# A change to a kernel

A Trainium2 kernel in raw Bass. Each change is traced through the code before it is run; then its result is given, and at the end why.

## The inputs

From the reference program:

~~~python
D_MODEL = 2048
BATCH = 1
SEQ = 1024
DEPTH = 1
DEC_BATCH = 8
DEC_SEQ = 16
PAST_LEN = 256
CHUNK = 64
EPS = 1e-6
HEADS_A = 8
KV_HEADS_A = 2
GROUP_A = HEADS_A // KV_HEADS_A
HEAD_DIM_A = 128
IDX_HEADS = 16
IDX_DIM = 64
TOPK_MAX = 256
Q_BLOCK = 128
HEADS_B = 8
DK_B = 128
DV_B = 128
CONV_W = 4
WIDTH_A = HEADS_A * HEAD_DIM_A
KV_WIDTH_A = KV_HEADS_A * HEAD_DIM_A
WIDTH_B = HEADS_B * DV_B
QKV_B = HEADS_B * (2 * DK_B + DV_B)
D_MIX = WIDTH_A + WIDTH_B
PROJ_SIZES = (WIDTH_A, KV_WIDTH_A, KV_WIDTH_A, WIDTH_A, IDX_HEADS * IDX_DIM, IDX_DIM, IDX_HEADS,
              QKV_B, WIDTH_B, HEADS_B, HEADS_B)
PROJ_TOTAL = sum(PROJ_SIZES)
IDX_SCALE = (IDX_HEADS * IDX_DIM) ** -0.5
kernel_name = 'dsa_gated_deltanet_parallel_stream'
_drawn_inputs = setup_inputs
def setup_inputs(seed: int = 0) -> dict:
    key = jax.random.key(seed)
    ks = jax.random.split(key, 16)
    f32 = jnp.float32
    x_prompt = jax.random.normal(ks[0], (BATCH, SEQ, D_MODEL), f32)
    x_sample = jax.random.normal(ks[1], (DEC_BATCH, DEC_SEQ, D_MODEL), f32)
    cache_k = jax.random.normal(ks[2], (DEPTH, DEC_BATCH, PAST_LEN, KV_HEADS_A, HEAD_DIM_A), f32)
    cache_v = jax.random.normal(ks[3], (DEPTH, DEC_BATCH, PAST_LEN, KV_HEADS_A, HEAD_DIM_A), f32)
    cache_idx_k = jax.random.normal(ks[4], (DEPTH, DEC_BATCH, PAST_LEN, IDX_DIM), f32)
    state_conv = jax.random.normal(ks[5], (DEPTH, DEC_BATCH, CONV_W - 1, QKV_B), f32)
    state_delta = 0.1 * jax.random.normal(ks[6], (DEPTH, DEC_BATCH, HEADS_B, DK_B, DV_B), f32)
    norm_w = 1.0 + 0.01 * jax.random.normal(ks[7], (DEPTH, D_MODEL), f32)
    w_in = jax.random.normal(ks[8], (DEPTH, D_MODEL, PROJ_TOTAL), f32) * (D_MODEL ** -0.5)
    conv_w = jax.random.normal(ks[9], (DEPTH, CONV_W, QKV_B), f32) * (CONV_W ** -0.5)
    a_log = jnp.log(jax.random.uniform(ks[10], (DEPTH, HEADS_B), f32, 1.0, 16.0))
    dt = jnp.exp(jax.random.uniform(ks[11], (DEPTH, HEADS_B), f32, jnp.log(1e-3), jnp.log(1e-1)))
    dt_bias = dt + jnp.log(-jnp.expm1(-dt))
    gnorm_w = 1.0 + 0.01 * jax.random.normal(ks[12], (DEPTH, DV_B), f32)
    w_out = jax.random.normal(ks[13], (DEPTH, D_MIX, D_MODEL), f32) * (D_MIX ** -0.5)
    final_norm_w = 1.0 + 0.01 * jax.random.normal(ks[14], (D_MODEL,), f32)
    return {'x_prompt': x_prompt, 'x_sample': x_sample, 'cache_k': cache_k, 'cache_v': cache_v,
            'cache_idx_k': cache_idx_k, 'state_conv': state_conv, 'state_delta': state_delta,
            'norm_w': norm_w, 'w_in': w_in, 'conv_w': conv_w, 'a_log': a_log, 'dt_bias': dt_bias,
            'gnorm_w': gnorm_w, 'w_out': w_out, 'final_norm_w': final_norm_w}
def setup_inputs(seed=0):
    import zlib
    import numpy as np
    out = dict(_drawn_inputs(seed))
    spreads = {}
    factors = {'norm_w': 3.025, 'gnorm_w': 8.0, 'final_norm_w': 5.557}
    for name, (base, spread) in spreads.items():
        noise = np.random.default_rng([zlib.crc32(name.encode()), seed]).standard_normal(out[name].shape)
        drawn = base * np.exp(spread * noise) if base else spread * noise
        out[name] = __import__('jax').numpy.asarray(drawn.astype(out[name].dtype))
    for name, factor in factors.items():
        out[name] = (out[name] * factor).astype(out[name].dtype)
    return out
~~~

## The kernel

This version passes the check below. Parts that the changes do not touch are left out, as marked.

~~~python
from contextlib import ExitStack
import concourse.bass as bass
from concourse import mybir
F32 = mybir.dt.float32
F32R = mybir.dt.float32r
BF16 = mybir.dt.bfloat16
ACT = mybir.ActivationFunctionType
ALU = mybir.AluOpType
AX_X = mybir.AxisListType.X
P = 128
D = 2048
KT = D // P
SEQ = 1024
DEC_B, DEC_T, PAST = 8, 16, 256
NT = SEQ // P
TILES = NT + 1
TOK = TILES * P
# ... lines 18 to 21 left out
GROUP = H // KV
HD = 128
IH, ID = 16, 64
PROMPT_TOP = 256
LS = PAST + DEC_T
SAMPLE_TOP = LS // 4
CONV = 4
C_Q, C_K, C_V, C_Z = 0, 1024, 1280, 1536
C_QI, C_KI, C_WI, C_B, C_ZB, C_AB = 2560, 3584, 3648, 3664, 6736, 7760
PROJ = 7776
# ... lines 32 to 39 left out
CK = KT // NCH
# ... lines 41 to 44 left out
def normalise_inputs(nc, io, hH, hL, ident):
    with ExitStack() as ctx:
        def sbt(name, shape, dt=F32):
            return ctx.enter_context(nc.sbuf_tensor(name, shape, dt))
# ... lines 49 to 52 left out
        SLOTS = 3
# ... lines 54 to 59 left out
        turned = [ctx.enter_context(nc.psum_tensor(f"turned{i}", [P, 4, P], F32)) for i in range(4)]
# ... lines 61 to 63 left out
        x_loaded = [sem(f"x_loaded{i}") for i in range(SLOTS)]
# ... lines 65 to 142 left out
def project_and_select(nc, io, scratch, hH, hL, ident, done_with):
    with ExitStack() as ctx:
        def sbt(name, shape, dt=F32):
            return ctx.enter_context(nc.sbuf_tensor(name, shape, dt))
# ... lines 147 to 150 left out
        proj, masks, smask = scratch["proj"], scratch["mask"], scratch["sample_mask"]
# ... lines 152 to 155 left out
        score = sbt("score", [P, SEQ])
# ... lines 157 to 182 left out
        turned, turned_out, new_k_stored = map(sem, ["turned", "turned_out", "new_k_stored"])
# ... lines 184 to 200 left out
        with nc.Block() as block:
# ... lines 202 to 323 left out
            def _(pe):
                pe.sem_inc(products, STEPS * CREDIT)
                def block_products(s, cols):
                    for c in range(NCH):
                        pe.wait_ge(low_ready, s * NCH + c + 1 + NCH * CREDIT)
                        for g in range(3):
                            if c == 0:
                                pe.wait_ge(evacuated, s * 3 + g + 1)
                            for k in range(CK):
                                kk = c * CK + k
                                tok = slice(g * G3, (g + 1) * G3)
# ... lines 335 to 377 left out
                def prompt_index(i, t):
                    pe.wait_ge(idx_loaded, 16 * (5 + DEC_B))
                    pe.wait_ge(q_loaded, 16 * i)
                    for u, (hd, c) in enumerate(RELS[t], rel_base[t]):
                        pe.wait_ge(relu_done, u - BANKS_REL + 1)
                        width = min(512, (t + 1) * P - c)
                        rows = slice(hd % 2 * ID, hd % 2 * ID + ID)
# ... lines 385 to 395 left out
            def _(dve):
                steps = [0]
# ... lines 398 to 445 left out
        self.sem, self.per = sem, per
# ... lines 447 to 454 left out
def prepare_heads(nc, io, scratch, keep, ident, done_with):
    with ExitStack() as ctx:
        def sbt(name, shape, dt=F32):
            return ctx.enter_context(nc.sbuf_tensor(name, shape, dt))
        def sem(name):
            return ctx.enter_context(nc.semaphore(name))
        proj = scratch["proj"]
# ... lines 462 to 471 left out
        loaded, tabled, built, stepped, acted, turned, moved, stored = map(
# ... lines 473 to 479 left out
        with nc.Block() as block:
# ... lines 481 to 538 left out
            def _(pe):
# ... lines 540 to 544 left out
                for t in range(TILES):
# ... lines 546 to 549 left out
                    last.then_inc(turned, 1)
# ... lines 551 to 557 left out
            def _(act):
# ... lines 559 to 564 left out
                for t in range(TILES):
                    act.wait_ge(turned, t + 2)
# ... lines 567 to 575 left out
            def _(dve):
# ... lines 577 to 582 left out
                dve.wait_ge(turned, 1)
# ... lines 584 to 606 left out
def weave(main, between):
    out, done = [], 0
    for i, step in enumerate(main):
        upto = (i + 1) * len(between) // len(main)
        out += [step] + between[done:upto]
        done = upto
    return out
def head_order(first, last):
    finish = [] if first else FINISH
    def score(t):
        return [("A_logits", t), ("A_bias", t), ("A_max", t), ("A_exp", t)]
# ... lines 618 to 640 stand in the diff
    for step, every in (("D_solve_sample", 0), ("D_sample_state", 2), ("D_sample_turn", 3), ("D_sample_new", 1), ("D_sample_out", 2)):
        s += every
        levels.insert(levels.index(("D_level", s)), (step, 0))
    order += levels
    rest = ([] if last else [("N_done", 0)]) + score(4)
    for t in range(4, NT):
        rest += attend(t, t + 1 < NT)
    rest += [("A_turn_o", NT - 1)]
    if not last:
        k = len(rest) * 3 // 4
# ... lines 651 to 657 stand in the diff
PAIRS5 = [(0, 2), (2, 4), (4, 6), (6, 8), (8, 9)]
LEVEL_STEPS = [(m, g) for m in range(1, LEVELS) for g in range(5) if g < 4 or m < SAMPLE_LEVELS]
LAG = 2
NORMS = [("N_squares", 0), ("N_sum", 0), ("N_sum", 1), ("N_norms", 0), ("N_unit", 0), ("N_unit", 1)]
PREPARE = [("N_rows", 1), ("N_tails", 0)] + [("N_tap", n) for n in range(3)] + [("N_conv", i) for i in range(9)] \
    + [("N_silu", n) for n in range(3)] + [("N_turn", t) for t in range(TILES)] + NORMS
FINISH = [("P_norms", 0)] + [("P_out", g) for g in range(3)]
def run_heads(nc, io, scratch, keep, ident):
    with ExitStack() as ctx:
        def sbt(name, shape, dt=F32):
            return ctx.enter_context(nc.sbuf_tensor(name, shape, dt))
        def signal(name, per):
            return Signal(ctx.enter_context(nc.semaphore(name)), per)
        proj, mix = scratch["proj"], scratch["mix"]
# ... lines 672 to 681 left out
        qkT = sbt("qkT", [P, TILES, 2, P])
# ... lines 683 to 695 left out
        uw = sbt("uw", [P, TILES, 2, P])
        S = sbt("S", [P, P])
        Ss = sbt("Ss", [P, DEC_B, P])
        vn = sbt("vn", [P, P])
        vn_sample = sbt("vn_sample", [P, P])
# ... lines 701 to 706 stand in the diff
        qk_sq = y[:, 0:2, :].rearrange("p n (t c) -> p t n c", t=TILES)
        lg = [sbt(f"lg{i}", [P, SEQ]) for i in range(2)]
        PT = [sbt(f"PT{i}", [P, NT, P]) for i in range(2)]
        am = sbt("am", [P, NT, 4])
# ... lines 711 to 718 stand in the diff
            ("rows_turned", 1), ("rows_ready", 1), ("pads_ready", 1), ("taps", 6), ("convolved", 18), ("silued", 3)))
        tails_ready, tails_turned, tails_out, nat_turned, nat_ready = (signal(n, k) for n, k in (
            ("tails_ready", 2), ("tails_turned", 1), ("tails_out", 1), ("nat_turned", TILES), ("nat_ready", TILES)))
        gates_cur, squares, norms, rooted, scaled, kv_scaled = (signal(n, k) for n, k in (
            ("gates_cur", 1), ("squares", 1), ("norms", 6), ("rooted", 1), ("scaled", 2), ("kv_scaled", 3)))
        qk_turned, qk_ready, cum_done, diff_ready, decay_ready, last_ready = (signal(n, k) for n, k in (
            ("qk_turned", 5), ("qk_ready", 5), ("cum_done", TILES), ("diff_ready", 2 * TILES), ("decay_ready", TILES), ("last_ready", TILES)))
        NS = len(LEVEL_STEPS)
        gram_done, a_ready, level_ready, b0_turned, tu_first = (signal(n, k) for n, k in (
            ("gram_done", TILES), ("a_ready", 2 * TILES), ("level_ready", 3 * LEVELS), ("b0_turned", 3), ("tu_first", 6)))
        wt_done, wt_ready, z_done, tu_ready = (signal(n, NS) for n in ("wt_done", "wt_ready", "z_done", "tu_ready"))
# ... lines 730 to 736 stand in the diff
            ("o_squares", TILES), ("o_norms", 2), ("o_rooted", 1), ("o_scaled", 1), ("o_turned", 3), ("zb_silu", 1), ("mixb_ready", 3)))
        PARTS = [(t, q) for t in range(NT) for q in range(0, t + 1, 4)]
        za_silu, lg_done, lg_ready, max_ready, bias_ready, exp_ready = (signal(n, k) for n, k in (
            ("za_silu", 1), ("lg_done", NT), ("lg_ready", NT), ("max_ready", NT + 1), ("bias_ready", NT), ("exp_ready", NT)))
        p_turned, p_ready = signal("p_turned", len(PARTS)), signal("p_ready", len(PARTS))
        pv_done, inv_ready, on_ready, on_turned, mixa_ready = (signal(n, NT) for n in ("pv_done", "inv_ready", "on_ready", "on_turned", "mixa_ready"))
        zeros_ready = ctx.enter_context(nc.semaphore("zeros_ready"))
        at = [sum((k + 1) * P for k in range(t)) for t in range(NT)]
        def wait(eng, sig, h, k):
            eng.wait_ge(sig.sem, sig.now(h, k))
        def wait_before(eng, sig, h, k):
            eng.wait_ge(sig.sem, sig.before(h, k))
        def part(t, q):
            return PARTS.index((t, q)) + 1
        def quad(b):
            return big[:, b, :].rearrange("p (t c) -> p t c", t=4)
        def run(order, steps, h):
            for name, k in order:
                if name in steps:
                    steps[name](h + {"N": 1, "P": -1}.get(name[0], 0), k)
        def over_heads(eng, steps):
            run(PREPARE, steps, -1)
            run(head_order(True, False), steps, 0)
            with eng.Fori(1, H - 1) as h:
                run(head_order(False, False), steps, h)
            run(head_order(False, True), steps, H - 1)
            run(FINISH, steps, H)
# ... lines 764 to 770 stand in the diff
                    sp.dma_start(conv_rows[0:3 * DEC_B, :, :], io["state_conv"].rearrange("a b j (n c) -> (a b j) n c", n=3)[:, :, bass.ds(h * P, P)]).then_inc(rows_loaded.sem, 16)
                    sp.dma_start(conv_rows[3 * DEC_B:ROWS, :, :], io["conv_w"].rearrange("a j (n c) -> (a j) n c", n=3)[:, :, bass.ds(h * P, P)]).then_inc(rows_loaded.sem, 16)
                    wait_before(sp, convolved, h, 18)
                    wait_before(sp, tails_ready, h, 2)
                    for n in range(3):
# ... lines 776 to 786 stand in the diff
                def load_state(h):
                    wait_before(sp, sm_stored, h, 16)
                    sp.dma_start(Ss[:, :, :], io["state_delta"].rearrange("a b h k v -> k (a h) b v")[:, bass.ds(h, 1), :, :].rearrange("k h b v -> k (h b) v")).then_inc(s_loaded.sem, 16)
                def store_tails(h):
                    wait(sp, tails_out, h, 1)
                    sp.dma_start(io["new_conv_prompt"].rearrange("a b j (n c) -> (a b j) n c", n=3)[:, :, bass.ds(h * P, P)], tailN[3 * DEC_B:, :, :]).then_inc(tail_stored.sem, 16)
                    sp.dma_start(io["new_conv_sample"].rearrange("a b j (n c) -> (a b j) n c", n=3)[:, :, bass.ds(h * P, P)], tailN[0:3 * DEC_B, :, :]).then_inc(tail_stored.sem, 16)
                def store(h):
                    wait(sp, sm_state, h, DEC_B)
                    sp.dma_start(io["new_delta_sample"].rearrange("a b h k v -> k (a h) b v")[:, bass.ds(h, 1), :, :].rearrange("k h b v -> k (h b) v"), Ss[:, :, :]).then_inc(sm_stored.sem, 16)
                def store_mixa(h):
                    wait(sp, mixa_ready, h, NT)
                    sp.dma_start(mix[bass.ds(h * P, P), 0:SEQ], mixA[:, :]).then_inc(mixa_stored.sem, 16)
                def store_state(h):
                    wait(sp, s_ready, h, NT)
                    sp.dma_start(io["new_delta_prompt"].rearrange("a b h k v -> k (a b h) v")[:, bass.ds(h, 1), :], S[:, :].unsqueeze(1)).then_inc(state_stored.sem, 16)
                def store_mixb(h):
                    wait(sp, mixb_ready, h, 3)
# ... lines 805 to 811 stand in the diff
                    load_state(h)
                    if not last:
                        store_tails(h + 1)
# ... lines 815 to 823 stand in the diff
                with sp.Fori(1, H - 2) as h:
                    store_mixb(h - 1)
# ... lines 826 to 831 left out
                for sig in (mixa_stored, mixb_stored, state_stored, sm_stored, tail_stored):
                    sp.wait_ge(sig.sem, sig.now(H - 1, sig.per))
            @block.gpsimd
            def _(pool):
                for sig in (kv_scaled, level_ready, sm_mask):
                    pool.sem_inc(sig.sem, sig.per)
# ... lines 838 to 858 left out
                def levels(h, s):
# ... lines 860 to 877 left out
            def _(act):
                for sig in (rows_ready, taps, silued, tails_ready, tails_out, nat_ready, squares, rooted, qk_ready, decay_ready, last_ready, wt_ready, uw_ready, uw_sample,
                            o1_ready, sm_out, o_squares, o_rooted, zb_silu, za_silu, exp_ready, p_ready):
                    act.sem_inc(sig.sem, sig.per)
                act.wait_ge(zeros_ready, 2)
                do = nc.scalar.activation
                copy = lambda out, in_, **kw: nc.scalar.activation(out, in_, ACT.Copy, **kw)
                def rows(h, _k):
                    wait(act, rows_turned, h, 1)
                    copy(cw[:, :, :], big[:, 5, 0:3 * P].rearrange("p (n c) -> p n c", n=3)[:, :, 0:ROWS]).then_inc(rows_ready.sem, 1)
                def tails(h, _k):
                    wait(act, x_loaded, h, 96)
                    wait_before(act, tails_turned, h, 1)
                    copy(tail[:, :, 0:3 * DEC_B].rearrange("p n (b j) -> p n b j", b=DEC_B), xsm[:, :, :, DEC_T:]).then_inc(tails_ready.sem, 1)
                    copy(tail[:, :, 3 * DEC_B:], xin[:, :, SEQ:]).then_inc(tails_ready.sem, 1)
                    wait(act, tails_turned, h, 1)
                    act.wait_ge(tail_stored.sem, tail_stored.before(h, 32))
                    copy(tailN[:, :, :], big[0:27, 5, 0:3 * P].rearrange("p (n c) -> p n c", n=3)).then_inc(tails_out.sem, 1)
                def tap(h, n):
# ... lines 897 to 900 left out
                    copy(y[:, n, 0:SEQ], xin[:, n, 0:SEQ], scale=w).then_inc(taps.sem, 1)
                    copy(y[:, n, SEQ:].rearrange("p (b t) -> p b t", b=DEC_B), xsm[:, n, :, 0:DEC_T], scale=w).then_inc(taps.sem, 1)
# ... lines 903 to 905 left out
                def natural(h, t):
# ... lines 907 to 909 left out
                    copy(nat[:, t, :, :], big[:, 5, 0:3 * P].rearrange("p (n c) -> p n c", n=3)).then_inc(nat_ready.sem, 1)
# ... lines 911 to 916 left out
                def qk_out(h, i):
                    k = min(2, TILES - 2 * i)
                    wait(act, qk_turned, h, i + 1)
                    copy(qkT[:, 2 * i:2 * i + k, :, :], quad(i % 2)[:, 0:2 * k, :].rearrange("p (t n) c -> p t n c", n=2)).then_inc(qk_ready.sem, 1)
                def decay(h, t):
# ... lines 922 to 928 left out
                    else:
                        do(egl[:, NT:], cum[:, 0:P].rearrange("p (b t) -> p b t", t=DEC_T)[:, :, DEC_T - 1], ACT.Exp).then_inc(last_ready.sem, 1)
                def level(h, s):
                    if s < NS:
                        lo, hi = PAIRS5[LEVEL_STEPS[s][1]]
                        wait(act, wt_done, h, s + 1)
                        if s > LAG:
# ... lines 936 to 942 stand in the diff
                    do(zb[:, :], zb[:, :], ACT.Silu).then_inc(zb_silu.sem, 1)
                def solve(h, t):
                    wait(act, uw_done, h, t + 1)
# ... lines 946 to 952 stand in the diff
                def sample_new(h, _k):
                    wait(act, sm_vn, h, 1)
                    wait_before(act, o_turned, h, 3)
                    copy(o[:, NT, :], big[:, 4, P:2 * P], scale=cur[:, G_EXP, NT:TILES]).then_inc(o1_ready.sem, 1)
                def state(h, t):
                    wait(act, oo_done, h, t + 1)
                    copy(o[:, t, :], big[:, 2 + t % 2, 0:P], scale=cur[:, G_EXP, t:t + 1]).then_inc(o1_ready.sem, 1)
                def square(h, t):
                    wait(act, o_ready, h, 1 if t == NT else t + 2)
                    if t == NT:
                        wait_before(act, mixb_stored, h, 16)
# ... lines 964 to 966 left out
                    do(osq[:, 3, :], osq[:, 2, :], ACT.Sqrt).then_inc(o_rooted.sem, 1)
                def exps(h, t):
# ... lines 969 to 987 stand in the diff
                            oo_done, sm_done, sm_back, sm_ds, o_turned, lg_done, p_turned, pv_done, on_turned):
                    pe.sem_inc(sig.sem, sig.per)
                def rows(h, at_start):
                    wait(pe, rows_loaded, h, 32)
                    if not at_start:
                        wait_before(pe, mixb_ready, h - 1, 3)
                    wait_before(pe, nat_ready, h, TILES)
                    for n in range(3):
                        last = pe.transpose(big[:, 5, n * P:(n + 1) * P], conv_rows[:, n, :], ident[:, :])
                    last.then_inc(rows_turned.sem, 1)
                def tails(h, _k):
                    wait(pe, tails_ready, h, 2)
                    wait(pe, rows_ready, h, 1)
                    for n in range(3):
                        last = pe.transpose(big[0:27, 5, n * P:(n + 1) * P], tail[:, n, :], ident[:, :])
                    last.then_inc(tails_turned.sem, 1)
                def natural(h, t):
# ... lines 1005 to 1009 left out
                    for n in range(3):
                        last = pe.transpose(big[:, 5, n * P:(n + 1) * P], y[:, n, t * P:(t + 1) * P], ident[:, :])
                    last.then_inc(nat_turned.sem, 1)
                def logits_of(kv):
# ... lines 1014 to 1020 stand in the diff
                        if t == 4:
                            wait(pe, o_ready, h, 1)
                        for c in range(0, w, 512):
                            e = min(512, w - c)
                            o_ = big[:, 4 + c // 512, 0:e]
                            pe.matmul(o_, K["identb"][:, :], K["mask"][:, at[t] + c:at[t] + c + e], start=True, stop=False)
# ... lines 1027 to 1044 stand in the diff
                        if t:
                            wait(pe, mixa_ready, h, t)
                        for kb in range(t + 1):
                            last = pe.matmul(big[:, 7, 0:P], PT[t % 2][:, kb, :], K["vN"][:, kb, kv, :], start=(kb == 0), stop=(kb == t))
                        last.then_inc(pv_done.sem, 1)
                    return values
                def turn_o(h, t):
                    wait(pe, on_ready, h, t + 1)
                    pe.transpose(big[:, 7, P:2 * P], oN[:, :], ident[:, :]).then_inc(on_turned.sem, 1)
                def qk_turn(h, i):
                    if i == 0:
# ... lines 1056 to 1058 left out
                        wait_before(pe, uw_ready, h, NT)
# ... lines 1060 to 1065 left out
                def decay(h, t):
# ... lines 1067 to 1076 left out
                    pe.matmul(big[:, t % 2, 0:2 * P], qkT[:, t, 1, :], qkT[:, t, :, :], start=True, stop=True).then_inc(gram_done.sem, 1)
# ... lines 1078 to 1118 left out
                def solve(h, t):
# ... lines 1120 to 1122 left out
                    else:
                        wait(pe, uw_ready, h, t)
                    pe.matmul(big[:, 1, 0:P], TU[:, t, 1, :], vb[:, t, :], start=True, stop=True)
                    pe.matmul(big[:, 1, P:2 * P], kbe[:, t, :], TU[:, t, 1, :], start=True, stop=True).then_inc(uw_done.sem, 1)
                def solve_sample(h, _k):
                    wait(pe, tu_ready, h, LEVEL_STEPS.index((SAMPLE_LEVELS - 1, 4)) + 1)
                    wait(pe, kv_scaled, h, 3)
                    wait(pe, lg_ready, h, 4)
                    wait(pe, mixa_ready, h, 4)
                    pe.matmul(big[:, 4, 0:P], TU[:, NT, 1, :], vb[:, NT, :], start=True, stop=True)
# ... lines 1133 to 1143 stand in the diff
                    pe.transpose(big[:, 4, 0:P], swq[:, 0, :], ident[:, :])
                    pe.transpose(big[:, 4, P:2 * P], swq[:, 1, :], ident[:, :]).then_inc(sm_back.sem, 1)
                def sample_out(h, _k):
                    wait(pe, sm_vn, h, 1)
                    wait(pe, o1_ready, h, 1)
                    pe.matmul(big[:, 4, 0:P], qkd[:, NT, :], vn_sample[:, :], start=True, stop=True).then_inc(sm_ds.sem, 1)
                    wait(pe, sm_mask, h, 1)
# ... lines 1151 to 1156 stand in the diff
                        wait(pe, s_ready, h, t)
                    pe.matmul(big[:, 0, 0:P], uw[:, t, 1, :], S[:, :], start=True, stop=True).then_inc(ws_done.sem, 1)
                    if t >= 2:
                        wait(pe, o_ready, h, t)
                    pe.matmul(big[:, 2 + t % 2, 0:P], qkT[:, t, 0, :], S[:, :], start=True, stop=True)
# ... lines 1162 to 1167 left out
                def out(h, g):
                    lo, hi = QUADS[g]
                    if g == 0:
                        wait(pe, o_scaled, h, 1)
                        wait(pe, lg_ready, h, NT)
                        wait(pe, p_ready, h, len(PARTS))
                        wait(pe, mixa_ready, h, NT)
                    for t in range(lo, hi):
                        last = pe.transpose(quad(OUT_BANKS[g])[:, t - lo, :], o[:, t, :], ident[:, :])
# ... lines 1177 to 1183 stand in the diff
                run(PREPARE, steps(0), -1)
                run(head_order(True, False), steps(0), 0)
                with pe.Fori(1, GROUP) as h:
                    run(head_order(False, False), steps(0), h)
                with pe.Fori(GROUP, H - 1) as h:
                    run(head_order(False, False), steps(1), h)
                run(head_order(False, True), steps(1), H - 1)
                run(FINISH, steps(1), H)
            @block.vector
            def _(dve):
                for sig in (pads_ready, convolved, norms, gates_cur, scaled, diff_ready, a_ready, tu_first, tu_ready, state_zero, vn_ready, s_ready, o_ready,
                            sm_vn, sm_state, o_norms, o_scaled, mixb_ready, max_ready, lg_ready, bias_ready, inv_ready, on_ready, mixa_ready):
                    dve.sem_inc(sig.sem, sig.per)
                V = nc.vector
                def conv(h, i):
                    n, j = i // 3, i % 3 + 1
                    w = cw[:, n, 3 * DEC_B + j:3 * DEC_B + j + 1]
                    wait(dve, taps, h, 2 * n + 2)
                    if j > 1:
                        wait(dve, convolved, h, 6 * n + 2 * (j - 1))
                    V.scalar_tensor_tensor(out=y[:, n, 0:SEQ], in0=xin[:, n, j:j + SEQ], scalar=w, in1=y[:, n, 0:SEQ], op0=ALU.mult, op1=ALU.add).then_inc(convolved.sem, 1)
                    ys = y[:, n, SEQ:].rearrange("p (b t) -> p b t", b=DEC_B)
                    V.scalar_tensor_tensor(out=ys, in0=xsm[:, n, :, j:j + DEC_T], scalar=w, in1=ys, op0=ALU.mult, op1=ALU.add).then_inc(convolved.sem, 1)
                def rows(h, _k):
                    wait(dve, rows_ready, h, 1)
                    V.tensor_copy(xsm[:, :, :, 0:3], cw[:, :, 0:3 * DEC_B].rearrange("p n (b j) -> p n b j", b=DEC_B)).then_inc(pads_ready.sem, 1)
                def bias(h, t):
                    w = (t + 1) * P
                    if t == 0:
                        wait_before(dve, max_ready, h, NT + 1)
                        wait_before(dve, p_turned, h, len(PARTS))
                    wait(dve, lg_done, h, t + 1)
                    if t >= 2:
                        wait(dve, p_turned, h, part(t - 1, 0) - 1)
                    src = big[:, 4:6, :].rearrange("p b c -> p (b c)")[:, 0:w]
                    V.tensor_tensor(lg[t % 2][:, 0:w], src, K["alibi"][:, SEQ - w:SEQ], ALU.add).then_inc(lg_ready.sem, 1)
                def biggest(h, t):
                    w = (t + 1) * P
                    wait(dve, lg_ready, h, t + 1)
                    V.tensor_reduce(am[:, t, 0:1], lg[t % 2][:, 0:w], AX_X, ALU.max).then_inc(max_ready.sem, 1)
# ... lines 1224 to 1230 left out
                def scale(h, t):
                    wait(dve, inv_ready, h, t + 1)
                    wait(dve, pv_done, h, t + 1)
                    V.tensor_scalar(oN[:, :], big[:, 7, 0:P], am[:, t, 3:4], None, ALU.mult).then_inc(on_ready.sem, 1)
                def turn_o(h, t):
                    if t == 0:
                        wait(dve, za_silu, h, 1)
                        wait_before(dve, mixa_stored, h, 16)
                    wait(dve, on_turned, h, t + 1)
                    V.tensor_tensor(mixA[:, t * P:(t + 1) * P], big[:, 7, P:2 * P], za[:, t * P:(t + 1) * P], ALU.mult).then_inc(mixa_ready.sem, 1)
                def gates(h, _k):
                    wait_before(dve, o_ready, h, TILES)
                    wait_before(dve, kv_scaled, h, 3)
                    V.tensor_copy(cur[:, :, :], K["gates"][:, bass.ds(h, 1), :, :].rearrange("p h g t -> p (h g) t")).then_inc(gates_cur.sem, 1)
# ... lines 1245 to 1344 left out
def kept_tensors(nc, ctx):
# ... lines 1346 to 1351 left out
    return {n: ctx.enter_context(nc.sbuf_tensor("keep_" + n, s, dt)) for n, (s, dt) in shapes.items()}
def attend_samples(nc, io, scratch, keep, ident):
    with ExitStack() as ctx:
        def sbt(name, shape, dt=F32):
            return ctx.enter_context(nc.sbuf_tensor(name, shape, dt))
        def sem(name):
            return ctx.enter_context(nc.semaphore(name))
        proj, mix = scratch["proj"], scratch["mix"]
# ... lines 1360 to 1376 left out
        lg = [sbt(f"lgs{i}", [P, LS]) for i in range(2)]
# ... lines 1378 to 1384 left out
        turned, moved, lg_done, lg_ready, bias_ready, exp_ready = map(
            sem, ["s_turned", "s_moved", "s_lg_done", "s_lg_ready", "s_bias_ready", "s_exp_ready"])
        p_turned, p_ready, pv_done, inv_ready, on_ready, on_turned, mixed, stored = map(
            sem, ["s_p_turned", "s_p_ready", "s_pv_done", "s_inv_ready", "s_on_ready", "s_on_turned", "s_mixed", "s_stored"])
        with nc.Block() as block:
            @block.sync
            def _(sp):
                sp.dma_start(kn[:, :, :, :], io["cache_k"].rearrange("a b (n p) k d -> p (a b) n (k d)", p=P)).then_inc(cache_loaded, 16)
                for k in range(KV):
                    for b in range(DEC_B):
                        at = SEQ + b * DEC_T
                        rows = slice(C_Q + k * GROUP * P, C_Q + (k + 1) * GROUP * P)
# ... lines 1397 to 1541 left out
def project_out(nc, io, scratch):
    with ExitStack() as ctx:
        def sbt(name, shape, dt=F32):
            return ctx.enter_context(nc.sbuf_tensor(name, shape, dt))
        def sem(name):
            return ctx.enter_context(nc.semaphore(name))
# ... lines 1548 to 1566 left out
        x_loaded = [sem(f"ox_loaded{i}") for i in range(2)]
# ... lines 1568 to 1585 left out
        with nc.Block() as block:
            @block.sync
            def _(sp):
                sp.dma_start(fw[:, :], io["final_norm_w"].rearrange("(a d) -> a d", a=1).to_broadcast([P, D])).then_inc(fw_loaded, 16)
                n = 0
                def load_mix(j):
# ... lines 1592 to 1594 left out
                    rows = slice(q * CK * P, (q + 1) * CK * P)
# ... lines 1596 to 1719 left out
def build(nc, io):
    scratch = {
        "proj": nc.dram_tensor("proj_scratch", (PROJ, TOK), F32, kind="Internal").ap(),
        "mask": nc.dram_tensor("mask_scratch", (NT, P, SEQ), BF16, kind="Internal").ap(),
        "sample_mask": nc.dram_tensor("sample_mask_scratch", (P, LS), BF16, kind="Internal").ap(),
        "mix": nc.dram_tensor("mix_scratch", (2 * H * P, TOK), F32, kind="Internal").ap(),
    }
    with ExitStack() as ctx:
        ident = ctx.enter_context(nc.sbuf_tensor("ident", [P, P], F32))
# ... lines 1729 to 1754 left out
~~~

## The check

Each version is built for the chip and then run in the instruction-level simulator with its race detector on. The run must end, and the outputs must be finite and agree with the reference within bounds. A version can fail by a data race, a semaphore race, a deadlock, NaN or inf, wrong values, a read of memory that it has not written, or a refusal by the build. The simulator fills memory that was never written with NaN and refuses most reads of bytes that still belong to an earlier tile.

## Change 1, to the kernel above

~~~diff
--- before.py
+++ after.py
@@ -618,23 +618,26 @@
     def attend(t, following):
         ahead = score(t + 1) if following else [None] * 4
         turn_o = ("A_turn_o", t - 1) if t not in (0, 4) else None
-        steps = [ahead[0], ("A_turn_p", t), ahead[1], turn_o, ahead[2], ("A_values", t), ahead[3], ("A_scale", t)]
+        turn_p2 = ("A_turn_p2", t) if t >= 4 else None
+        steps = [ahead[0], ("A_turn_p", t), ahead[1], turn_p2, turn_o, ahead[2], ("A_values", t), ahead[3], ("A_scale", t)]
         return [step for step in steps if step]
     grams = [("D_decay", 0)]
     for t in range(1, TILES):
         grams += [("D_decay", t), ("D_gram", t - 1)]
     grams += [("D_gram", TILES - 1)]
-    turns = [("D_gates", 0), ("D_keys", 0)] + [("D_turn", i) for i in range(5)] + [("A_gate", 0)] + grams[:5]
+    turns = [("D_gates", 0), ("D_keys", 0)] + [("D_turn", i) for i in range(5)]
     rows = [] if last else [("N_rows", 0), ("N_tails", 0)]
     early = attend(0, True) + attend(1, True) + attend(2, True)
-    taps = [] if last else [("N_tap", 0), ("N_conv", 0), ("N_tap", 1), ("N_tap", 2)]
-    order = weave(turns, finish + score(0) + rows) + weave(grams[5:], weave(early, taps))
+    taps = [] if last else [("N_tap", n) for n in range(3)]
+    score0 = score(0)
+    order = weave(turns, finish[:1] + score0[:3]) + [("A_gate", 0), score0[3]]
+    order += weave(grams[:7], finish[1:] + rows) + weave(grams[7:], taps[:1] + weave(early, taps[1:]))
     order += [("D_first", g) for g in range(len(QUADS))]
     levels = [("D_level", s) for s in range(len(LEVEL_STEPS) + LAG)]
-    split = len(levels) * 3 // 5
+    split = len(levels) * 2 // 3
     fill = attend(3, False) + [("A_turn_o", 3), ("D_gate", 0)]
     if not last:
-        fill = weave([("N_conv", i) for i in range(1, 9)] + [("N_silu", n) for n in range(3)], fill)
+        fill = weave([("N_conv", i) for i in range(9)] + [("N_silu", n) for n in range(3)], fill)
     turned = [] if last else [("N_turn", t) for t in range(TILES)] + NORMS[:2]
     levels = weave(levels[:split], fill) + weave(levels[split:], turned)
     s = LEVEL_STEPS.index((SAMPLE_LEVELS - 1, 4)) + LAG + 4
@@ -651,7 +654,7 @@
         rest = weave(rest[:k], NORMS[2:]) + rest[k:]
     states = [("D_solve", 0)]
     for t in range(NT):
-        states += ([("D_solve", t + 1)] if t + 1 < NT else []) + [("D_read", t), ("D_state", t), ("D_square", t - 1 if t else NT)]
+        states += [("D_read", t)] + ([("D_solve", t + 1)] if t + 1 < NT else []) + [("D_state", t), ("D_square", t - 1 if t else NT)]
     return order + weave(states, rest) + [("D_square", NT - 1)]
 OUT_BANKS = (5, 7, 6)
 QUADS = [(0, 4), (4, 8), (8, 9)]
@@ -701,6 +704,7 @@
         o = sbt("o", [P, TILES, P])
         zb, za, qa = sbt("zb", [P, TOK]), sbt("za", [P, SEQ]), sbt("qa", [P, SEQ])
         mixB = sbt("mixB", [P, TOK])
+        wq = sbt("wq", [P, DEC_B, 2, DEC_T])
         swq = sbt("swq", [P, 2, P])
         vmask = decays
         o_sq = mixB[:, :].rearrange("p (t c) -> p t c", t=TILES)
@@ -711,8 +715,8 @@
         oN = sbt("oN", [P, P])
         mixA = sbt("mixA", [P, SEQ])
         big = ctx.enter_context(nc.psum_tensor("big", [P, 8, 512], F32))
-        rows_loaded, x_loaded, qz_loaded, zb_loaded, s_loaded = (signal(n, k) for n, k in (
-            ("rows_loaded", 32), ("x_loaded", 96), ("qz_loaded", 32), ("zb_loaded", 16), ("s_loaded", 16)))
+        rows_loaded, x_loaded, qa_loaded, za_loaded, zb_loaded, s_loaded = (signal(n, k) for n, k in (
+            ("rows_loaded", 32), ("x_loaded", 96), ("qa_loaded", 16), ("za_loaded", 16), ("zb_loaded", 16), ("s_loaded", 16)))
         mixa_stored, mixb_stored, state_stored, sm_stored, tail_stored = (signal(n, k) for n, k in (
             ("mixa_stored", 16), ("mixb_stored", 16), ("state_stored", 16), ("sm_stored", 16), ("tail_stored", 32)))
         rows_turned, rows_ready, pads_ready, taps, convolved, silued = (signal(n, k) for n, k in (
@@ -730,7 +734,7 @@
         uw_done, uw_ready, state_zero, ws_done, vn_ready, ds_done, s_ready = (signal(n, k) for n, k in (
             ("uw_done", NT), ("uw_ready", NT), ("state_zero", 1), ("ws_done", NT), ("vn_ready", NT), ("ds_done", NT), ("s_ready", NT)))
         oo_done, o1_ready, o_ready = signal("oo_done", NT), signal("o1_ready", TILES), signal("o_ready", TILES)
-        solved_sample, uw_sample = signal("solved_sample", 1), signal("uw_sample", 1)
+        solved_sample, uw_sample = signal("solved_sample", 1), signal("uw_sample", 3)
         sm_done, sm_out, sm_back, sm_vn, sm_mask, sm_ds, sm_state = (signal(n, k) for n, k in (
             ("sm_done", 1), ("sm_out", 1), ("sm_back", 1), ("sm_vn", 1), ("sm_mask", 1), ("sm_ds", 3), ("sm_state", DEC_B)))
         o_squares, o_norms, o_rooted, o_scaled, o_turned, zb_silu, mixb_ready = (signal(n, k) for n, k in (
@@ -764,7 +768,7 @@
         with nc.Block() as block:
             @block.sync
             def _(sp):
-                for sig in (mixa_stored, mixb_stored, state_stored, sm_stored, tail_stored, rows_loaded, x_loaded, qz_loaded, zb_loaded, s_loaded):
+                for sig in (mixa_stored, mixb_stored, state_stored, sm_stored, tail_stored, rows_loaded, x_loaded, qa_loaded, za_loaded, zb_loaded, s_loaded):
                     sp.sem_inc(sig.sem, sig.per)
                 def load_x(h):
                     wait_before(sp, rows_turned, h, 1)
@@ -776,11 +780,12 @@
                         rows = proj[bass.ds(h * P + (C_B + n * H * P), P), :]
                         sp.dma_start(xin[:, n, 3:], rows[:, 0:SEQ]).then_inc(x_loaded.sem, 16)
                         sp.dma_start(xsm[:, n, :, 3:], rows[:, SEQ:TOK].rearrange("p (b t) -> p b t", b=DEC_B)).then_inc(x_loaded.sem, 16)
-                def load_qz(h):
+                def load_qa(h):
                     wait_before(sp, lg_done, h, NT)
+                    sp.dma_start(qa[:, :], proj[bass.ds(h * P + C_Q, P), 0:SEQ]).then_inc(qa_loaded.sem, 16)
+                def load_za(h):
                     wait_before(sp, mixa_ready, h, NT)
-                    sp.dma_start(qa[:, :], proj[bass.ds(h * P + C_Q, P), 0:SEQ]).then_inc(qz_loaded.sem, 16)
-                    sp.dma_start(za[:, :], proj[bass.ds(h * P + C_Z, P), 0:SEQ]).then_inc(qz_loaded.sem, 16)
+                    sp.dma_start(za[:, :], proj[bass.ds(h * P + C_Z, P), 0:SEQ]).then_inc(za_loaded.sem, 16)
                 def load_zb(h):
                     wait_before(sp, mixb_ready, h, 3)
                     sp.dma_start(zb[:, :], proj[bass.ds(h * P + C_ZB, P), :]).then_inc(zb_loaded.sem, 16)
@@ -805,7 +810,8 @@
                     sp.dma_start(mix[bass.ds(h * P + H * P, P), :], mixB[:, :]).then_inc(mixb_stored.sem, 16)
                 sp.wait_ge(zeros_ready, 2)
                 load_x(0)
-                load_qz(0)
+                load_qa(0)
+                load_za(0)
                 store_tails(0)
                 def head(h, last=False, load=True):
                     load_zb(h)
@@ -815,9 +821,11 @@
                     store(h)
                     if load:
                         load_x(h + 2)
+                    if not last:
+                        load_qa(h + 1)
                     store_mixa(h)
                     if not last:
-                        load_qz(h + 1)
+                        load_za(h + 1)
                     store_state(h)
                 load_x(1)
                 head(0)
@@ -936,7 +944,7 @@
                             wait(act, z_done, h, s - LAG)
                         copy(WT[s % (LAG + 1)][:, 0:hi - lo, :], quad(s % 2)[:, 0:hi - lo, :]).then_inc(wt_ready.sem, 1)
                 def gate_a(h, _k):
-                    wait(act, qz_loaded, h, 32)
+                    wait(act, za_loaded, h, 16)
                     do(za[:, :], za[:, :], ACT.Silu).then_inc(za_silu.sem, 1)
                 def gate_b(h, _k):
                     wait(act, zb_loaded, h, 16)
@@ -946,7 +954,9 @@
                     copy(uw[:, t, :, :], big[:, 1, 0:2 * P].rearrange("p (n c) -> p n c", n=2)).then_inc(uw_ready.sem, 1)
                 def solve_sample(h, _k):
                     wait(act, solved_sample, h, 1)
-                    copy(uw[:, NT, :, :], big[:, 4, 0:2 * P].rearrange("p (n c) -> p n c", n=2)).then_inc(uw_sample.sem, 1)
+                    copy(wq[:, :, 0, :], big[:, 4, P:2 * P].rearrange("p (b t) -> p b t", b=DEC_B)).then_inc(uw_sample.sem, 1)
+                    copy(wq[:, :, 1, :], qkT[:, NT, 0, :].rearrange("p (b t) -> p b t", b=DEC_B)).then_inc(uw_sample.sem, 1)
+                    copy(uw[:, NT, 0, :], big[:, 4, 0:P]).then_inc(uw_sample.sem, 1)
                 def sample_state(h, _k):
                     wait(act, sm_done, h, 1)
                     copy(swq[:, :, :].rearrange("p n (b t) -> p b n t", b=DEC_B), big[:, 4, 0:2 * P].rearrange("p (b n t) -> p b n t", b=DEC_B, n=2)).then_inc(sm_out.sem, 1)
@@ -969,19 +979,18 @@
                     w = (t + 1) * P
                     wait(act, bias_ready, h, t + 1)
                     do(lg[t % 2][:, 0:w], lg[t % 2][:, 0:w], ACT.Exp, scale=SCALE, bias=am[:, t, 1:2], accum_out=am[:, t, 2:3]).then_inc(exp_ready.sem, 1)
-                def p_out(h, t):
-                    for q in range(0, t + 1, 4):
-                        k = min(4, t + 1 - q)
-                        wait(act, p_turned, h, part(t, q))
-                        if q == 0 and t >= 2:
-                            wait(act, pv_done, h, t - 1)
-                        copy(PT[t % 2][:, q:q + k, :], quad(6)[:, 0:k, :]).then_inc(p_ready.sem, 1)
+                def p_out(h, t, q=0):
+                    k = min(4, t + 1 - q)
+                    wait(act, p_turned, h, part(t, q))
+                    if q == 0 and t >= 2:
+                        wait(act, pv_done, h, t - 1)
+                    copy(PT[t % 2][:, q:q + k, :], quad(6)[:, 0:k, :]).then_inc(p_ready.sem, 1)
                 over_heads(act, {
                     "N_rows": rows, "N_tails": tails, "N_tap": tap, "N_silu": silu, "N_turn": natural,
                     "N_squares": head_squares, "N_norms": root, "D_turn": qk_out, "D_solve_sample": solve_sample, "D_decay": decay, "D_level": level,
                     "D_gate": gate_b, "A_gate": gate_a, "D_solve": solve, "D_sample_state": sample_state, "D_sample_new": sample_new,
                     "D_state": state, "D_square": square, "P_norms": out_root,
-                    "A_exp": exps, "A_turn_p": p_out})
+                    "A_exp": exps, "A_turn_p": p_out, "A_turn_p2": lambda h, t: p_out(h, t, 4)})
             @block.tensor
             def _(pe):
                 for sig in (rows_turned, tails_turned, nat_turned, qk_turned, cum_done, gram_done, b0_turned, wt_done, z_done, uw_done, solved_sample, ws_done, ds_done,
@@ -1014,7 +1023,7 @@
                     def logits(h, t):
                         w = (t + 1) * P
                         if t == 0:
-                            wait(pe, qz_loaded, h, 32)
+                            wait(pe, qa_loaded, h, 16)
                             wait_before(pe, lg_ready, h, NT)
                         else:
                             wait(pe, lg_ready, h, t)
@@ -1027,18 +1036,17 @@
                             last = pe.matmul(o_, qa[:, t * P:(t + 1) * P], K["kT"][:, kv, c:c + e], start=False, stop=True)
                         last.then_inc(lg_done.sem, 1)
                     return logits
-                def turn_p(h, t):
+                def turn_p(h, t, q=0):
                     wait(pe, exp_ready, h, t + 1)
-                    for q in range(0, t + 1, 4):
-                        if t == 0:
-                            wait_before(pe, mixb_ready, h, 3)
-                        if t == 4 and q == 0:
-                            wait(pe, sm_state, h, DEC_B)
-                        if q or t:
-                            wait(pe, p_ready, h, part(t, q) - 1)
-                        for kb in range(q, min(q + 4, t + 1)):
-                            last = pe.transpose(quad(6)[:, kb - q, :], lg[t % 2][:, kb * P:(kb + 1) * P], ident[:, :])
-                        last.then_inc(p_turned.sem, 1)
+                    if t == 0:
+                        wait_before(pe, mixb_ready, h, 3)
+                    if t == 4 and q == 0:
+                        wait(pe, sm_state, h, DEC_B)
+                    if q or t:
+                        wait(pe, p_ready, h, part(t, q) - 1)
+                    for kb in range(q, min(q + 4, t + 1)):
+                        last = pe.transpose(quad(6)[:, kb - q, :], lg[t % 2][:, kb * P:(kb + 1) * P], ident[:, :])
+                    last.then_inc(p_turned.sem, 1)
                 def values_of(kv):
                     def values(h, t):
                         wait(pe, p_ready, h, part(t, t // 4 * 4))
@@ -1133,11 +1141,9 @@
                     pe.matmul(big[:, 4, P:2 * P], kbe[:, NT, :], TU[:, NT, 1, :], start=True, stop=True).then_inc(solved_sample.sem, 1)
                 def sample_state(h, _k):
                     wait(pe, s_loaded, h, 16)
-                    wait(pe, uw_sample, h, 1)
+                    wait(pe, uw_sample, h, 3)
                     for b in range(DEC_B):
-                        tok = slice(b * DEC_T, (b + 1) * DEC_T)
-                        pe.matmul(big[:, 4, b * 2 * DEC_T:b * 2 * DEC_T + DEC_T], Ss[:, b, :], uw[:, NT, 1, tok], start=True, stop=True)
-                        last = pe.matmul(big[:, 4, b * 2 * DEC_T + DEC_T:(b + 1) * 2 * DEC_T], Ss[:, b, :], qkT[:, NT, 0, tok], start=True, stop=True)
+                        last = pe.matmul(big[:, 4, b * 2 * DEC_T:(b + 1) * 2 * DEC_T], Ss[:, b, :], wq[:, b, :, :], start=True, stop=True)
                     last.then_inc(sm_done.sem, 1)
                 def sample_turn(h, _k):
                     wait(pe, sm_out, h, 1)
@@ -1151,6 +1157,7 @@
                     for half in range(2):
                         pe.matmul(big[:, 6 + half, :], kd[:, NT, :], vmask[:, 4 * half:4 * half + 4, :], start=True, stop=True).then_inc(sm_ds.sem, 1)
                 def read(h, t):
+                    wait(pe, uw_ready, h, t + 1)
                     if t == 0:
                         wait(pe, state_zero, h, 1)
                     else:
@@ -1177,7 +1184,7 @@
                     last.then_inc(o_turned.sem, 1)
                 def steps(kv):
                     return {
-                        "N_rows": rows, "N_tails": tails, "N_turn": natural, "A_logits": logits_of(kv), "A_turn_p": turn_p,
+                        "N_rows": rows, "N_tails": tails, "N_turn": natural, "A_logits": logits_of(kv), "A_turn_p": turn_p, "A_turn_p2": lambda h, t: turn_p(h, t, 4),
                         "A_values": values_of(kv), "A_turn_o": turn_o, "D_turn": qk_turn, "D_decay": decay, "D_first": first,
                         "D_level": level, "D_solve": solve, "D_sample_state": sample_state, "D_sample_turn": sample_turn,
                         "D_sample_out": sample_out, "D_read": read, "D_state": state, "P_out": out, "D_solve_sample": solve_sample, "N_done": prepared}
~~~

### Trace

1. Hunks in order.
- `attend`: adds `A_turn_p2` for t >= 4.
- `head_order`: `D_turn` steps are woven with `P_norms` and three score(0) steps; `P_out` moves among grams; `N_conv` 0 moves to the fill; split becomes 2/3.
- `states`: `D_read` t moves ahead of `D_solve` t+1.
- New SBUF tensor `wq` [128, 8, 2, 16].
- `qz_loaded` (32) becomes `qa_loaded` and `za_loaded` (16 each).
- `uw_sample` goes from 1 to 3 per head.
- SP: `load_qz` is split, and `load_qa(h+1)` goes ahead of `store_mixa(h)`.
- ACT: gate wait; three copies in `solve_sample`; `p_out` by part.
- PE: logits wait; `turn_p` by part; one matmul per b in `sample_state`; new `uw_ready` wait in `read`; step tables.

2. `turn_p`/`p_out` split. PARTS runs (0,0),(1,0),(2,0),(3,0),(4,0),(4,4),(5,0),... up to 12 entries.
- For t=0..3 one part each, as before.
- t=4: q=0 waits `sm_state` and p_ready 4, then increments p_turned to 5. ACT waits 5 and pv_done 3, copies, p_ready 5. q=4 waits p_ready `part(4,4)-1` = 5, transposes kb=4, p_turned 6. ACT copies 1 block, p_ready 6.
- t=7: parts 11 and 12, kb 4..7.

`values` waits `part(t, t // 4 * 4)`, the last part. The closure `lambda h, t: p_out(h, t, 4)` matches `steps[name](h, k)`. Both PE and ACT have both names, and t < 4 never emits the second, so counts reach 12 per head.

3. Can bias t+1, now issued between the parts, destroy `lg` being transposed? Part 2 of t reads `lg[t % 2]`; bias t+1 writes the other one, after waiting `part(t, 0) - 1`, i.e. all parts of t-1. Bias t+2 waits every part of t. PE order in attend(5): logits 6, turn_p 5, turn_p2 5, turn_o 4, values 5. DVE: bias 6, turn_o 4, max 6, values 5, scale 5. Every wait names an earlier step, so no cycle.

4. Split loads. `load_qa` overwrites `qa`, whose printed readers are logits; it waits lg_done of the previous head, all 8, attached to each last matmul, and matmuls complete in order. `load_za` overwrites `za`, read and written by the Silu and read by DVE `turn_o`; mixa_ready 8 follows both. Each semaphore has one DMA of 16 per head, and the next DMA is issued only after consumers of the former one have passed, so no early completion of another DMA can fill a wait. Both new names are in SP's initial `sem_inc` list, matching consumer waits of 16 for the head.

5. Does SP's order hang? Head h: load_zb, load_state, store_tails(h+1), store(h), load_x(h+2), load_qa(h+1), store_mixa(h), load_za(h+1), store_state(h).
- load_x(h+2) needs convolved for h+1, produced in head h's fill.
- load_qa needs lg_done(h,8), in `rest`.
- None of these producers needs a load that SP issues later.
- `A_gate` of h+1 waits za(h+1), whose issue needs only mixa_ready(h,8).
- load_zb(h) waits mixb_ready(h-1), now made among the grams of head h; its consumer `D_gate` is at the end of the fill, later.

6. Start of the head. First weave, 7 and 4 items: gates, keys, P_norms, turn0, turn1, logits0, turn2, turn3, bias0, turn4, max0; then A_gate, exp0. Logits 0 now precedes `P_out`. It writes bank 4 only (w=128), after lg_ready of the previous head reached 8. `P_out` uses banks 5, 7, 6 and waits lg_ready, p_ready and mixa_ready of head h-1; the counters only rise, so a count already in head h still satisfies it. turn_p(0) on bank 6 waits mixb_ready; values 0 on bank 7 follows it; `N_rows` on bank 5 waits mixb_ready too and follows P_out in the list. `o` is next written in sample_new and state; sample_new waits o_turned of the previous head.

7. Could `P_out` meet decay's PSUM bank? The decay bank's lines are left out. Grams are printed on banks 0 and 1, and decay steps were already interwoven with attend steps on banks 4, 6, 7 and rows on bank 5. The printed lines give no sign of a decay in `P_out`'s banks; that part stays unseen.

8. Taps, conv, split. Taps remain after rows and after all `D_turn`. Conv 0 still waits taps 2; conv 1 waits conv 0's count; Silu follows nine convs. With NS = 27 if LEVELS is 7 and SAMPLE_LEVELS 4 (those constants are left out), levels are 29 and split is 19. The fill ends after level 18; `D_solve_sample` is placed before level 20, so `A_turn_o` 3, needed for mixa_ready 4, still comes first.

9. `wq`. ACT waits solved_sample, copies bank 4 cols 128:256 to `wq[:, :, 0, :]`, `qkT[:, NT, 0, :]` to `wq[:, :, 1, :]`, and cols 0:128 to `uw[:, NT, 0, :]`; shapes [128,8,16] agree on each side. PE waits uw_sample 3 before overwriting cols 0:256 of bank 4, so all reads are over. The single matmul has moving [128, 2, 16] and output 32 columns: col order W then q, as the two removed matmuls gave. Grouped moving operands with a flat output also occur in `vmask[:, 4 * half:...]`. All fp32, one bank. The removed column `uw[:, NT, 1]` has no printed reader left.

10. Is ACT's read of `qkT`, written by ACT itself, ordered? Issue order alone would not show it. The gram for NT reads `qkT` on PE ahead of solved_sample; its qk_ready wait is in left-out lines, but that PE read required it already. ACT then waits solved_sample, which carries that order. Rewriting `wq` next head follows a later solved_sample from PE, whose matmuls complete in order.

11. uw_sample readers: printed one is updated to 3, and ACT's initial increment uses sig.per. DVE's sample lines are left out; reading `uw[:, NT, 0]` to form vn also needs the transposed results (sm_back), which follow uw_sample 3 through sm_done and sm_out.

12. `states`. PE: solve 0, read 0, solve 1, state 0, read 1, ..., read 7, state 7. The moved read loses the uw_ready wait that the preceding solve supplied; `wait(pe, uw_ready, h, t + 1)` replaces it, and covers t=7 too. ACT: solve 0, solve 1, state 0, square NT; the first three wait on PE work already issuable. Read writes banks 0 and 2+t%2, solve bank 1; solve's order relative to state is unchanged.

13. Space: `wq` adds 1,024 bytes per partition; the total cannot be formed. One more semaphore is net added.

14. Weighing: no fault follows from printed lines. Riskiest is the overwrite of bank 4 and read of `wq` by `sample_state`, closed by `wait(pe, uw_sample, h, 3)`; next is the moved read, closed by its uw_ready wait. Residual risk is in left-out decay and DVE lines and the space total. The forecast is a pass.

Verdict before the run: it passes the check (chance of passing: 83 in 100).

### Result

The version passed the check.

## Why change 1 passed

A near version read memory that it had not written, or went out of bounds:

~~~text
RuntimeError: Attempt to read data for sbuf tensor uw (id: 95) accessed memory that's potentially conflicting with
  - hL (line 1737, 
~~~

From that version to this one:

~~~diff
--- before.py
+++ after.py
@@ -632,5 +632,5 @@
     score0 = score(0)
     order = weave(turns, finish[:1] + score0[:3]) + [("A_gate", 0), score0[3]]
-    order += weave(grams[:7], finish[1:] + rows) + weave(grams[7:], weave(early, taps))
+    order += weave(grams[:7], finish[1:] + rows) + weave(grams[7:], taps[:1] + weave(early, taps[1:]))
     order += [("D_first", g) for g in range(len(QUADS))]
     levels = [("D_level", s) for s in range(len(LEVEL_STEPS) + LAG)]
@@ -639,5 +639,5 @@
     if not last:
         fill = weave([("N_conv", i) for i in range(9)] + [("N_silu", n) for n in range(3)], fill)
-    turned = [] if last else [("N_turn", t) for t in range(TILES)] + NORMS[:3]
+    turned = [] if last else [("N_turn", t) for t in range(TILES)] + NORMS[:2]
     levels = weave(levels[:split], fill) + weave(levels[split:], turned)
     s = LEVEL_STEPS.index((SAMPLE_LEVELS - 1, 4)) + LAG + 4
@@ -652,5 +652,5 @@
     if not last:
         k = len(rest) * 3 // 4
-        rest = weave(rest[:k], NORMS[3:]) + rest[k:]
+        rest = weave(rest[:k], NORMS[2:]) + rest[k:]
     states = [("D_solve", 0)]
     for t in range(NT):
@@ -1158,4 +1158,5 @@
                         pe.matmul(big[:, 6 + half, :], kd[:, NT, :], vmask[:, 4 * half:4 * half + 4, :], start=True, stop=True).then_inc(sm_ds.sem, 1)
                 def read(h, t):
+                    wait(pe, uw_ready, h, t + 1)
                     if t == 0:
                         wait(pe, state_zero, h, 1)
~~~

It could most easily have broken where `D_read` moved ahead of `D_solve` t+1. PE's `read` takes `uw[:, t, 1, :]` as an operand, and ACT's `solve` writes `uw[:, t, :, :]` and increments `uw_ready`. In the old order, `D_solve` t+1 came first, and its `wait(pe, uw_ready, h, t)` (there with t+1) covered the read for t = 0 to 6. That wait did not cover t = 7.

In the new order PE runs solve 0, read 0, solve 1. Without a new wait, read 0 waits only for `state_zero`, which says nothing about ACT's copy. The version that passed has `wait(pe, uw_ready, h, t + 1)` as the first line of `read`.

The near version lacks that line. Its message names a read of `uw` in bytes that conflict with `hL`: `uw` had not been written there, so the bytes still counted as the earlier tensor's. The read is likely read 0 of head 0; the message names no instruction. The other differences change where the taps and norms are woven in. The deciding rule, that a cross-engine dependency needs a wait, is stated by the Trainium skill in its architecture overview; the refusal of stale bytes comes from the message.

The trace in hindsight. The forecast was right. Step 12 decided it: it saw that the moved read loses "the uw_ready wait that the preceding solve supplied" and named the line that replaces it. Step 14 ranked this second, behind the `wq` and bank 4 handover; the near run shows that this wait is needed, and does not test the handover. The 12 parts, the weave of 7 and 4 items, and the 1,024 bytes recount correctly. Step 7 (decay's bank), step 10 (the gram's `qk_ready` wait), step 11 (DVE's sample lines) and step 13 (the space total) rested on left-out lines; step 8 guessed `LEVELS` and `SAMPLE_LEVELS`. The pass settles steps 7, 10, 11 and 13 for the simulator's check, but does not confirm the guessed constants; no chip run is shown.

To carry over. When a step is moved ahead of another on the same engine, list the waits that the overtaken step performed, and check that the moved step's own waits or earlier waits on that engine still cover the producer of each operand it reads.
